# A change to a kernel

A Trainium2 kernel in Tile for eight cores. Each change is traced through the code before it is run; then its result is given, and at the end why.

## The inputs

From the reference program:

~~~python
D_MODEL = 1024
BATCH = 1
SEQ = 512
DEPTH = 2
CHUNK = 64
MEM_LEN = 256
Q_BLOCK = 128
RMS_EPS = 1e-6
NEG_INF = -1e30
FOX_HEAD_DIM = 64
FOX_HEADS = (D_MODEL // 2) // FOX_HEAD_DIM
DIFF_QK_DIM = 64
DIFF_V_DIM = 2 * DIFF_QK_DIM
DIFF_HEADS = (D_MODEL // 2) // DIFF_V_DIM
ATTN_IN_WIDTH = 3 * FOX_HEADS * FOX_HEAD_DIM + FOX_HEADS + DIFF_HEADS * (4 * DIFF_QK_DIM + DIFF_V_DIM)
MLSTM_HEADS = 4
MLSTM_V_DIM = D_MODEL // MLSTM_HEADS
MLSTM_QK_DIM = MLSTM_V_DIM // 2
MLSTM_CONV = 4
MLSTM_IN_WIDTH = 2 * MLSTM_HEADS * MLSTM_QK_DIM + 2 * MLSTM_HEADS * MLSTM_V_DIM + 2 * MLSTM_HEADS
XATTN_HEADS = 4
XATTN_HEAD_DIM = D_MODEL // XATTN_HEADS
D_FF = 256 * math.ceil(8 * D_MODEL / 3 / 256)
FFN_CONV = 3
N_EVEN = (DEPTH + 1) // 2
N_ODD = DEPTH // 2
kernel_name = "fox_diff_mlstm_convffn_hybrid"
~~~

The reference program's inputs, by name, type and shape, before any split over the cores:

~~~text
x: bfloat16 [1, 512, 1024]
mem: bfloat16 [1, 256, 1024]
mix_norm: bfloat16 [2, 1024]
xattn_norm: bfloat16 [2, 1024]
mem_norm: bfloat16 [2, 1024]
ffn_norm: bfloat16 [2, 1024]
attn_w_in: bfloat16 [1, 1024, 3080]
attn_fox_bf: bfloat16 [1, 8]
diff_lq1: bfloat16 [1, 64]
diff_lk1: bfloat16 [1, 64]
diff_lq2: bfloat16 [1, 64]
diff_lk2: bfloat16 [1, 64]
diff_subln: bfloat16 [1, 128]
attn_w_out: bfloat16 [1, 1024, 1024]
mlstm_w_in: bfloat16 [1, 1024, 3080]
mlstm_conv_qk: bfloat16 [1, 4, 1024]
mlstm_b_i: bfloat16 [1, 4]
mlstm_b_f: bfloat16 [1, 4]
mlstm_head_norm: bfloat16 [1, 1024]
mlstm_w_out: bfloat16 [1, 1024, 1024]
xattn_wq: bfloat16 [2, 1024, 1024]
xattn_wkv: bfloat16 [2, 1024, 2048]
xattn_wo: bfloat16 [2, 1024, 1024]
ffn_w_up: bfloat16 [2, 1024, 5632]
ffn_conv_w: bfloat16 [2, 3, 5632]
ffn_conv_b: bfloat16 [2, 5632]
ffn_w_down: bfloat16 [2, 2816, 1024]
final_norm: bfloat16 [1024]
~~~

## The kernel

This version passes the check below. Lines that stand in the diff are not repeated here, as marked.

~~~python
import math
import numpy as np
import concourse.bass as bass
from concourse import mybir
BF = mybir.dt.bfloat16
F32 = mybir.dt.float32
HF = mybir.dt.float16
A = mybir.AluOpType
ACT = mybir.ActivationFunctionType
AX = mybir.AxisListType
G8 = [list(range(8))]
EPS = 1e-6
S = 512
KT = 8
NEG = -1e30
LAM0 = 0.8 - 0.6 * math.exp(0.0)
def input_shard_spec():
    return {"ffn_w_down": (None, ("core_a", "core_b", "hbm"), None)}
def kernel(tc, ins, outs):
    nc = tc.nc
    V, SC, PE, GP, SP = nc.vector, nc.scalar, nc.tensor, nc.gpsimd, nc.sync
    from contextlib import ExitStack
    es = ExitStack()
    with es:
        wp = es.enter_context(tc.sbuf_pool(name="wp", bufs=1))
        wb = es.enter_context(tc.sbuf_pool(name="wb", bufs=3))
        cp = es.enter_context(tc.sbuf_pool(name="cp", bufs=1))
        ap_ = es.enter_context(tc.sbuf_pool(name="acts", bufs=1))
        tp = es.enter_context(tc.sbuf_pool(name="tmp", bufs=2))
# ... lines 30 to 35 stand in the diff
        GP.memset(ident_f[:], 0.0)
        GP.affine_select(out=ident_f[:], in_=ident_f[:], compare_op=A.not_equal, fill=1.0, base=0,
                         pattern=[[-1, 128]], channel_multiplier=1)
        ident = cp.tile([128, 128], BF, name="ident")
        V.tensor_copy(ident[:], ident_f[:])
        ident_h = cp.tile([128, 128], HF, name="ident_h")
        V.tensor_copy(ident_h[:], ident_f[:])
# ... lines 43 to 49 stand in the diff
        V.memset(ones[:], 1.0)
        epsc = cp.tile([128, 1], F32, name="epsc")
        V.memset(epsc[:], EPS)
        l16c = cp.tile([128, 1], F32, name="l16c")
        V.memset(l16c[:], math.log(1.0 / 16))
        l08c = cp.tile([128, 1], F32, name="l08c")
        V.memset(l08c[:], math.log(1.0 - LAM0))
        le2c = cp.tile([128, 1], F32, name="le2c")
        V.memset(le2c[:], math.log(EPS / 2))
        maskF = cp.tile([128, 128], BF, name="maskF")
        GP.memset(maskF[:], 0.0)
        GP.affine_select(out=maskF[:], in_=maskF[:], compare_op=A.is_ge, fill=NEG, base=0,
                         pattern=[[-1, 128]], channel_multiplier=1)
        maskT = cp.tile([128, 128], F32, name="maskT")
        GP.memset(maskT[:], 0.0)
        GP.affine_select(out=maskT[:], in_=maskT[:], compare_op=A.is_ge, fill=NEG, base=0,
                         pattern=[[1, 128]], channel_multiplier=-1)
# ... lines 67 to 99 stand in the diff
        SP.dma_start(out=pack[77:81, :], in_=ins["mlstm_conv_qk"][0, :, bass.ds(512 + hid * 128, 128)])
        SP.dma_start(out=pack[81:82, :], in_=ins["mlstm_head_norm"][:, bass.ds(pid * 128, 128)])
        lamv = cp.tile([128, 4, 64], BF, name="lamv")
        for i, n in enumerate(["diff_lq1", "diff_lk1", "diff_lq2", "diff_lk2"]):
            SP.dma_start(out=lamv[:, i, :], in_=ins[n][0].partition_broadcast(128))
# ... lines 105 to 142 stand in the diff
        load_ffn(0)
        def rstd_small(ss, n, eng=V):
            r = tp.tile([128, 1], F32, name="rs", tag="rs", bufs=8)
# ... lines 146 to 151 stand in the diff
            junk = tp.tile([128, 1024], BF, name="junk", tag="T2", bufs=8)
            SC.activation(junk[:], xb[:, b, :], ACT.Square, accum_out=rss[:, b:b + 1])
            pt = ps([128, 8, 128], BF)
            for k in range(8):
                PE.transpose(pt[:, k, :], xb[:, b, k * 128:(k + 1) * 128], ident[:])
            V.tensor_copy(xT[:, :, b * 128:(b + 1) * 128], pt[:])
        SC.activation(rss[:], rss[:], ACT.Ln, scale=1.0 / 1024, bias=epsc[:])
        SC.activation(rss[:], rss[:], ACT.Exp, scale=-0.5)
        pk_ps = ps([128, 128], BF)
        PE.transpose(pk_ps[:], pack[:], ident[:])
# ... lines 162 to 171 stand in the diff
            z = tp.tile([128, S], F32, name="z", tag="T2", bufs=8)
            V.tensor_scalar(z[:], z_ps[:], bias_ap, None, A.add)
            az = tp.tile([128, S], F32, name="az", tag="T2", bufs=8)
            SC.activation(az[:], z_ps[:], ACT.Abs, bias=bias_ap)
            SC.activation(az[:], az[:], ACT.Exp, scale=-1.0)
            SC.activation(az[:], az[:], ACT.Ln, bias=1.0)
            V.scalar_tensor_tensor(z[:], z[:], 0.0, az[:], A.min, A.subtract)
            Fb = ap_.tile([128, S], F32, name="Fb", tag="Fb")
            V.tensor_tensor_scan(Fb[:], ones[:], z[:], 0.0, A.mult, A.add)
            return Fb
        def proj(lhs_fn, m=128, src=None):
            p = ps([128, S])
# ... lines 184 to 192 stand in the diff
            rcb = tp.tile([128, 128], F32, name="rcb", tag="jk")
            V.tensor_copy(rcb[:], rss[:, b:b + 1].to_broadcast([128, 128]))
# ... lines 195 to 207 stand in the diff
        SC.activation(lz[:], lz[:], ACT.Exp, scale=-1.0)
        SC.activation(lz[:], lz[:], ACT.Ln, bias=1.0)
        V.scalar_tensor_tensor(lz[:], zc[:], 0.0, lz[:], A.min, A.subtract)
        Fps = ps([1, S])
        for b in range(4):
            PE.matmul(Fps[:, b * 128:], lz[:, b:b + 1], tri[:, 0:S - b * 128], start=(b == 0), stop=(b == 3),
                      skip_group_check=True)
        Frow = ap_.tile([1, S], F32, name="Frow")
        SC.copy(Frow[:], Fps[:])
        qkT = []
        for j in range(2):
            p = ps([128, S])
# ... lines 220 to 251 stand in the diff
                PT = tp.tile([128, S], F32, name="PT", tag="T2", bufs=8)
                if h == 0:
# ... lines 254 to 263 stand in the diff
                inc = cc.remote_dma_broadcast_einops(out[:], inp[:], remote_sem=recv, **kw)
                cc.wait_inc(recv, inc, acquire=[out[:]])
        memT = ap_.tile([128, 8, 256], BF, name="memT")
        mss = cp.tile([128, 2], F32, name="mss")
        for b in range(2):
            junk = tp.tile([128, 1024], BF, name="junk", tag="T2", bufs=8)
            SC.activation(junk[:], mem[:, b, :], ACT.Square, accum_out=mss[:, b:b + 1])
            pt = ps([128, 8, 128], BF)
            for k in range(8):
                PE.transpose(pt[:, k, :], mem[:, b, k * 128:(k + 1) * 128], ident[:])
            V.tensor_copy(memT[:, :, b * 128:(b + 1) * 128], pt[:])
        SC.activation(mss[:], mss[:], ACT.Ln, scale=1.0 / 1024, bias=epsc[:])
        SC.activation(mss[:], mss[:], ACT.Exp, scale=-0.5)
        mps = ps([128, 256])
        for b in range(2):
            rcb = tp.tile([128, 128], F32, name="rcb", tag="jk")
            V.tensor_copy(rcb[:], mss[:, b:b + 1].to_broadcast([128, 128]))
            PE.matmul(mps[:, b * 128:(b + 1) * 128], rcb[:], ident_f[:], start=True, stop=True)
        mrb = tp.tile([128, 256], F32, name="mrb", tag="T1", bufs=8)
        SC.copy(mrb[:], mps[:])
        wkl = ap_.tile([128, 8, 128], BF, name="wkl")
# ... lines 285 to 313 stand in the diff
        wif1 = wp.tile([128, 8, 2], BF, name="wif1")
        wslice("mlstm_w_in", 0, 2048 + hid, 1, wif1[:, :, 0:1])
        wslice("mlstm_w_in", 0, 2052 + hid, 1, wif1[:, :, 1:2])
        wslice("mlstm_w_in", 0, hid * 128, 128, mw[:, :, 0:128])
        wslice("mlstm_w_in", 0, 512 + hid * 128, 128, mw[:, :, 128:256])
        wslice("mlstm_w_in", 0, 1024 + pid * 128, 128, mw[:, :, 256:384])
        wslice("mlstm_w_in", 0, 2056 + pid * 128, 128, mw[:, :, 384:512])
        wout1 = big("wout1", ins["mlstm_w_out"][0])
        xwq[1] = big("xwq1", ins["xattn_wq"][1])
        xwo[1] = big("xwo1", ins["xattn_wo"][1])
        load_ffn(1)
        xres = ap_.tile([128, 8, 64], F32, name="xres0", tag="xres", bufs=2)
        pt = ps([128, 8, 64], BF)
        for k in range(8):
            PE.transpose(pt[:, k, :], x_own[:, k * 128:(k + 1) * 128], ident[0:64, 0:64])
        V.tensor_copy(xres[:], pt[:])
        def bc(ap, n=64):
            return ap.unsqueeze(2).to_broadcast([128, 8, n])
        def newres(old, y_ps):
            r = ap_.tile([128, 8, 64], F32, name="xres", tag="xres", bufs=2)
            V.tensor_tensor(r[:], old[:], y_ps[:].rearrange("p (a b) -> p a b", a=8), A.add)
            return r
        def sumsq_rstd(xr, extra=None):
            sq = tp.tile([128, 8, 64], BF, name="sq", tag="T1", bufs=8)
            SC.activation(sq[:], xr[:], ACT.Square)
            p = ps([128, 64])
            for k in range(8):
                PE.matmul(p[:], ones[:, 0:128], sq[:, k, :], start=(k == 0), stop=(k == 7))
            rs = tp.tile([128, 64], F32, name="rsb", tag="rsb")
            SC.activation(rs[:], p[:], ACT.Ln, scale=1.0 / 1024, bias=epsc[:])
            SC.activation(rs[:], rs[:], ACT.Exp, scale=-0.5, bias=l16c[:] if extra else 0.0)
            return rs
        def rsb(rs):
            return rs[:].unsqueeze(1).to_broadcast([128, 8, 64])
        def normed(xr, gain, dt=HF):
            t = tp.tile([128, 8, 64], F32, name="tg", tag="T2", bufs=8)
            V.tensor_tensor(t[:], xr[:], bc(gain), A.mult)
            rs = sumsq_rstd(xr)
            o = tp.tile([128, 8, 64], dt, name="xn", tag="T1", bufs=8)
# ... lines 353 to 382 stand in the diff
            lg = ps([128, 2, 256])
            for hh in range(2):
# ... lines 385 to 391 stand in the diff
            P = tp.tile([128, 2, 256], F32, name="xP", tag="T2", bufs=8)
            Pn = tp.tile([128, 2, 256], HF, name="xPn", tag="T1", bufs=8)
            sm = tp.tile([128, 2], F32, name="sm2", tag="sm2")
            tps = ps([128, 2, 2, 128], HF)
            for hh in range(2):
                SC.activation(P[:, hh, :], lg[:, hh, :], ACT.Exp, bias=nm[:, hh:hh + 1], accum_out=sm[:, hh:hh + 1])
            V.reciprocal(sm[:], sm[:])
            for hh in range(2):
                V.tensor_scalar(Pn[:, hh, :], P[:, hh, :], sm[:, hh:hh + 1], None, A.mult)
                for mt in range(2):
                    PE.transpose(tps[:, hh, mt, :], Pn[:, hh, mt * 128:(mt + 1) * 128], ident_h[:])
            PT = tp.tile([128, 2, 2, 128], HF, name="xPT", tag="T1", bufs=8)
            SC.copy(PT[:, 0], tps[:, 0])
            V.tensor_copy(PT[:, 1], tps[:, 1])
            op = ps([128, 512])
            for h in range(4):
                g, hh = h // 2, h % 2
# ... lines 409 to 415 stand in the diff
            V.tensor_copy(xo[:, 4:8], op[:, 256:512].rearrange("p (a b) -> p a b", a=4))
            yp = ps([128, 512])
            for ot in range(8):
                for k in range(8):
                    PE.matmul(yp[:, ot * 64:(ot + 1) * 64], xwo[l][:, k, ot * 128:(ot + 1) * 128], xo[:, k, :],
                              start=(k == 0), stop=(k == 7))
            return newres(x1, yp)
        def gather_norm(xr, gain):
            xn = normed(xr, gain)
            every = ap_.tile([128, 8, 512], HF, name="every", tag="every")
            exchange(every, xn, repeat="R p k t -> S p R (k t)")
            return every
# ... lines 428 to 440 stand in the diff
                us = []
                for h in range(2):
# ... lines 443 to 456 stand in the diff
                for m in range(3):
                    n = 128 if m < 2 else 96
                    PE.matmul(p[:], wdn[l][0:n, m, ft * 128:(ft + 1) * 128], hT[0:n, m, :], start=(m == 0), stop=(m == 2))
                eng = SC.copy if ft % 2 else V.tensor_copy
                eng(send[:, :, ft, :], p[:].rearrange("p (s t) -> p s t", s=8))
            recv = ap_.tile([128, 8, 512], HF, name="recv", tag="every")
            exchange(recv, send, rearrange="R p S f t -> S p R (f t)")
            yp = ps([128, 512])
            for r in range(8):
                PE.matmul(yp[:], ident[:], recv[:, r, :], start=(r == 0), stop=(r == 7))
            return newres(xr, yp)
        pr = tp.tile([128, 2, 64], F32, name="lampr", tag="lampr")
        V.tensor_tensor(pr[:], lamv[:, 0::2, :], lamv[:, 1::2, :], A.mult)
        ls = tp.tile([128, 2], F32, name="lams", tag="lams")
        V.tensor_reduce(ls[:], pr[:], AX.X, A.add)
        SC.activation(ls[:], ls[:], ACT.Exp)
        lam_init = LAM0
        nlam = cp.tile([128, 1], F32, name="nlam")
        V.tensor_scalar(nlam[:], ls[:, 1:2], ls[:, 0:1], lam_init, A.subtract, A.subtract)
        orc = ap_.tile([128, 8, 2, 64], F32, name="orc", tag="orc")
        exchange(orc, oT, rearrange="R p h (S t) -> S p R h t")
        dd = tp.tile([128, 4, 64], F32, name="dd", tag="T1", bufs=8)
        V.scalar_tensor_tensor(dd[:], orc[:, 1::2, 1, :], nlam[:], orc[:, 0::2, 1, :], A.mult, A.add)
        dsq = tp.tile([128, 4, 64], BF, name="dsq", tag="T1", bufs=8)
        SC.activation(dsq[:], dd[:], ACT.Square)
        dps = ps([128, 256])
        PE.matmul(dps[:], ones[:, 0:128], dsq[:].rearrange("p a b -> p (a b)"), start=True, stop=True)
# ... lines 484 to 501 stand in the diff
        for j in range(2):
            GP.tensor_copy(wif[:, j], wif1[:, :, j:j + 1].to_broadcast([128, 8, 128]))
        ifb_f = cp.tile([128, 2], F32, name="ifb_f")
        V.tensor_copy(ifb_f[:], ifb[:])
        ev1 = gather_norm(x3, g_mix(1))
        xs1 = esrc(ev1)
        f_ps = proj(lambda k: wif[:, 1, k, :], src=xs1)
        Fb = logsig_cumsum(f_ps, ifb_f[:, 1:2], "m")
        i_ps = proj(lambda k: wif[:, 0, k, :], src=xs1)
        ub = ap_.tile([128, S], F32, name="ub", tag="qkT0")
        V.scalar_tensor_tensor(ub[:], i_ps[:], ifb_f[:, 0:1], Fb[:], A.add, A.subtract)
        Mb = ap_.tile([128, S], F32, name="Mb", tag="qkT1")
        V.tensor_tensor_scan(Mb[:], ones[:], ub[:], 0.0, A.mult, A.max)
        ucol = ap_.tile([128, 4], F32, name="ucol")
        for j in range(4):
            jk = tp.tile([128, 128], F32, name="jk", tag="jk")
            V.scalar_tensor_tensor(jk[:], ub[:, j * 128:(j + 1) * 128], 1.0, ident_f[:], A.mult, A.mult,
                                   accum_out=ucol[:, j:j + 1])
        dfl = ap_.tile([128, S], F32, name="dfl", tag="vv")
        V.tensor_tensor(dfl[:], Fb[:], Mb[:], A.add)
        SC.activation(dfl[:], dfl[:], ACT.Exp, scale=-2.0, bias=le2c[:])
        GP.tensor_scalar(dfl[:], dfl[:], 1e18, None, A.min)
        qk = []
        for j in range(2):
            p = proj(lambda k: mw[:, k, j * 128:(j + 1) * 128], src=xs1)
            a = tp.tile([128, S], F32, name="ca", tag="T2", bufs=8)
            w = lambda t: pk[:, 73 + 4 * j + t:74 + 4 * j + t]
            SC.activation(a[:], p[:], ACT.Copy, scale=w(3))
            for t in (2, 1, 0):
                d = 3 - t
                V.scalar_tensor_tensor(a[:, d:], p[:, 0:S - d], w(t), a[:, d:], A.mult, A.add)
            th = tp.tile([128, S], F32, name="th", tag="T2", bufs=8)
            SC.activation(th[:], a[:], ACT.Tanh, scale=0.5)
# ... lines 535 to 540 stand in the diff
        SC.copy(vT[:], p[:])
        p = ps([128, 4, 128], HF)
# ... lines 543 to 554 stand in the diff
        for j in range(4):
            t0 = j * 128
            sp_ = ps([128, S])
            PE.matmul(sp_[:, t0:], qk[1][:, t0:t0 + 128], qk[0][:, t0:], start=True, stop=True)
            E = tp.tile([128, S], F32, name="E", tag="T2", bufs=8)
            md = tp.tile([128, 128], F32, name="md", tag="jk")
            V.tensor_tensor(md[:], maskT[:], Mb[:, t0:t0 + 128], A.subtract)
            SC.activation(E[:, t0:t0 + 128], md[:], ACT.Exp, bias=ucol[:, j:j + 1])
            if j < 3:
                SC.activation(E[:, t0 + 128:], Mb[:, t0 + 128:], ACT.Exp, bias=ucol[:, j:j + 1], scale=-1.0)
            Aj = tp.tile([128, S], BF, name="Aj", tag="T1", bufs=8)
            V.scalar_tensor_tensor(Aj[:, t0:], sp_[:, t0:], qks, E[:, t0:], A.mult, A.mult)
            PE.matmul(num[:, t0:], mv[:, j, :], Aj[:, t0:], start=(j == 0), stop=(j == 3))
            PE.matmul(den[:, t0:], ones[:, 0:128], Aj[:, t0:], start=(j == 0), stop=(j == 3))
        snd = ap_.tile([128, 2, S], BF, name="snd", tag="oT")
        V.tensor_tensor(snd[:, 0, :], num[:], gate[:], A.mult)
        nsq = tp.tile([128, S], BF, name="nsq", tag="T1", bufs=8)
        SC.activation(nsq[:], num[:], ACT.Square)
        d1 = tp.tile([128, S], F32, name="d1", tag="T2", bufs=8)
        SC.activation(d1[:], den[:], ACT.Square, scale=math.sqrt(EPS / 2))
        V.tensor_tensor(d1[:], d1[:], dfl[:], A.max)
        s2 = ps([128, S])
        PE.matmul(s2[:], ones[:, 0:128], nsq[:], start=True, stop=True)
        V.scalar_tensor_tensor(snd[:, 1, :], s2[:], 1.0 / 256, d1[:], A.mult, A.add)
        orc1 = ap_.tile([128, 8, 2, 64], BF, name="orc1", tag="orc")
        exchange(orc1, snd, rearrange="R p h (S t) -> S p R h t")
        hrs = tp.tile([128, 4, 64], F32, name="hrs", tag="T1", bufs=8)
        V.tensor_tensor(hrs[:], orc1[:, 0::2, 1, :], orc1[:, 1::2, 1, :], A.add)
        SC.activation(hrs[:], hrs[:], ACT.Ln)
        SC.activation(hrs[:], hrs[:], ACT.Exp, scale=-0.5)
        hn = tp.tile([128, 4, 2, 64], HF, name="hn", tag="T1", bufs=8)
        for j in range(2):
            V.tensor_tensor(hn[:, :, j, :], orc1[:, j::2, 0, :], hrs[:], A.mult)
        ksrc = [((lambda ot, r=r: wout1[:, r, ot * 128:(ot + 1) * 128]), hn[:, r // 2, r % 2, :]) for r in range(8)]
        x4 = token_local(1, x3, ksrc)
        x5 = ffn(1, x4)
        xf = normed(x5, g_fin)
        pt = ps([64, 8, 128], HF)
        for k in range(8):
            PE.transpose(pt[:, k, :], xf[:, k, :], ident_h[:])
        fo = ap_.tile([64, 1024], BF, name="fo")
        V.tensor_copy(fo[:, 0:512], pt[:, 0:4, :].rearrange("p a b -> p (a b)"))
        SC.copy(fo[:, 512:1024], pt[:, 4:8, :].rearrange("p a b -> p (a b)"))
        fe = wb.tile([64, 8, 1024], BF, name="fe", tag="wbig")
        exchange(fe, fo, repeat="R p f -> S p R f")
        SP.dma_start(out=outs[0][0].rearrange("(r p) f -> p r f", r=8), in_=fe[:])
~~~

## The check

Each version is built for the chip and then run in the instruction-level simulator with its race detector on. The run must end, and the outputs must be finite and agree with the reference within bounds. A version can fail by a data race, a semaphore race, a deadlock, NaN or inf, wrong values, a read of memory that it has not written, or a refusal by the build. The simulator fills memory that was never written with NaN and refuses most reads of bytes that still belong to an earlier tile. Tile gives a tile its slot at its first write; tiles of one tag take their slots in the order in which the code first writes them, while other ready work may be reordered; a deadlock over slots is found when the kernel is built.

## Change 1, to the kernel above

~~~diff
--- before.py
+++ after.py
@@ -30,6 +30,8 @@
         pp = es.enter_context(tc.psum_pool(name="ps", bufs=8))
         pid = nc.partition_id(engines=[mybir.EngineType.SP, mybir.EngineType.Activation, mybir.EngineType.Pool])
         hid = pid // 2
+        par = pid % 2
+        SC.preload_act_table_set("natural_log_exp_and_others")
         def ps(shape, dt=F32):
             return pp.tile(shape, dt, name="ps", tag="ps")
         ident_f = cp.tile([128, 128], F32, name="ident_f")
@@ -43,7 +45,7 @@
         onesr = cp.tile([1, 128], F32, name="onesr")
         V.memset(onesr[:], 1.0)
         tri = cp.tile([128, 512], F32, name="tri")
-        GP.memset(tri[:], -8.0)
+        GP.memset(tri[:], -1.0)
         GP.affine_select(out=tri[:], in_=tri[:], compare_op=A.is_ge, fill=0.0, base=0,
                          pattern=[[1, 512]], channel_multiplier=-1)
         ones = cp.tile([128, 512], BF, name="ones")
@@ -67,33 +69,38 @@
         maskD = cp.tile([128, 128], BF, name="maskD")
         V.memset(maskD[:], 0.0)
         V.memset(maskD[0:64, 64:128], NEG)
+        gpk = cp.tile([8, 128], BF, name="gpk")
+        SP.dma_start(out=gpk[:], in_=ins["mix_norm"][0].rearrange("(k p) -> k p", p=128))
         xb = ap_.tile([128, 4, 1024], BF, name="xb", tag="send")
         for b in range(4):
             SP.dma_start(out=xb[:, b, :], in_=ins["x"][0, b * 128:(b + 1) * 128, :])
         def wslice(name, l, col, n, tile_ap, eng=SP):
             eng.dma_start(out=tile_ap, in_=ins[name][l, :, bass.ds(col, n)].rearrange("(k p) c -> p k c", p=128))
         win = wp.tile([128, 8, 449], BF, name="win", tag="win")
-        wslice("attn_w_in", 0, 1536 + pid, 1, win[:, :, 448:449])
-        wslice("attn_w_in", 0, pid * 64, 64, win[:, :, 0:64])
-        wslice("attn_w_in", 0, 1544 + pid * 64, 64, win[:, :, 64:128])
-        wslice("attn_w_in", 0, 512 + pid * 64, 64, win[:, :, 128:192])
-        wslice("attn_w_in", 0, 2056 + pid * 64, 64, win[:, :, 192:256])
-        wslice("attn_w_in", 0, 1024 + pid * 64, 64, win[:, :, 256:320])
-        wslice("attn_w_in", 0, 2568 + hid * 128, 128, win[:, :, 320:448])
+        for col, n, at in ((1536 + pid, 1, 448), (1024 + pid * 64, 64, 256), (2568 + hid * 128, 128, 320),
+                           (pid * 64, 64, 0), (1544 + pid * 64, 64, 64), (512 + pid * 64, 64, 128),
+                           (2056 + pid * 64, 64, 192)):
+            wslice("attn_w_in", 0, col, n, win[:, :, at:at + n], eng=SC)
         wht = wb.tile([128, 2, 8, 449], HF, name="wht", tag="wbig")
         wkh = wb.tile([128, 2, 8, 256], HF, name="wkh", tag="wbig")
         whh, whlo = wht[:, 0], wht[:, 1].bitcast(BF)
         whl = [whh, whlo]
         foxb = cp.tile([128, 1], BF, name="foxb")
         SP.dma_start(out=foxb[:], in_=ins["attn_fox_bf"][0, bass.ds(pid, 1)].partition_broadcast(128))
-        x_own = ap_.tile([64, 1024], BF, name="x_own", tag="fo")
-        SP.dma_start(out=x_own[:], in_=ins["x"][0, bass.ds(pid * 64, 64), :])
         mem = ap_.tile([128, 2, 1024], BF, name="mem", tag="hT")
         SP.dma_start(out=mem[:], in_=ins["mem"][0].rearrange("(b p) d -> p b d", p=128))
         pack = cp.tile([128, 128], BF, name="pack")
         V.memset(pack[:], 0.0)
-        for i, n in enumerate(["mix_norm", "xattn_norm", "mem_norm", "ffn_norm"]):
+        for i, n in enumerate(["mix_norm", "mem_norm", "xattn_norm", "ffn_norm"]):
             SP.dma_start(out=pack[16 * i:16 * i + 16, :], in_=ins[n].rearrange("l (k p) -> (l k) p", p=128))
+        wkv = []
+        for l in range(2):
+            t = wp.tile([128, 8, 256], BF, name=f"wkv{l}")
+            wslice("xattn_wkv", l, pid * 128, 128, t[:, :, 0:128])
+            wslice("xattn_wkv", l, 1024 + pid * 128, 128, t[:, :, 128:256])
+            wkv.append(t)
+        x_own = ap_.tile([64, 1024], BF, name="x_own", tag="fo")
+        SP.dma_start(out=x_own[:], in_=ins["x"][0, bass.ds(pid * 64, 64), :])
         SP.dma_start(out=pack[64:72, :], in_=ins["final_norm"].rearrange("(k p) -> k p", p=128))
         SP.dma_start(out=pack[72:73, :], in_=ins["diff_subln"][:, :])
         SP.dma_start(out=pack[73:77, :], in_=ins["mlstm_conv_qk"][0, :, bass.ds(hid * 128, 128)])
@@ -105,38 +112,23 @@
         ifb = cp.tile([128, 2], BF, name="ifb")
         SP.dma_start(out=ifb[:, 0:1], in_=ins["mlstm_b_i"][0, bass.ds(hid, 1)].partition_broadcast(128))
         SP.dma_start(out=ifb[:, 1:2], in_=ins["mlstm_b_f"][0, bass.ds(hid, 1)].partition_broadcast(128))
-        wkv = []
+        cpk = cp.tile([16, 384], BF, name="cpk")
+        V.memset(cpk[:], 0.0)
         for l in range(2):
-            t = wp.tile([128, 8, 256], BF, name=f"wkv{l}")
-            wslice("xattn_wkv", l, pid * 128, 128, t[:, :, 0:128])
-            wslice("xattn_wkv", l, 1024 + pid * 128, 128, t[:, :, 128:256])
-            wkv.append(t)
+            for h in range(2):
+                c = h * 2816 + pid * 352
+                SP.dma_start(out=cpk[8 * l + 3 * h:8 * l + 3 * h + 3, 0:352], in_=ins["ffn_conv_w"][l, :, bass.ds(c, 352)])
+                SP.dma_start(out=cpk[8 * l + 6 + h:8 * l + 7 + h, 0:352], in_=ins["ffn_conv_b"][l:l + 1, bass.ds(c, 352)])
         def big(name, src):
             t = wb.tile([128, 8, 1024], BF, name=name, tag="wbig")
             SP.dma_start(out=t[:], in_=src.rearrange("(k p) c -> p k c", p=128))
             return t
-        wo_fox = wb.tile([128, 8, 1024], BF, name="wo_fox", tag="wbig")
-        SP.dma_start(out=wo_fox[0:64], in_=ins["attn_w_out"][0, 0:512, :].rearrange("(k p) c -> p k c", p=64))
-        wo_diff = wp.tile([128, 4, 1024], BF, name="wo_diff")
-        SP.dma_start(out=wo_diff[:], in_=ins["attn_w_out"][0, 512:1024, :].rearrange("(k p) c -> p k c", p=128))
-        xwq, xwo, wup, wdn, cw, cb = [None, None], [None, None], [None, None], [None, None], [None, None], [None, None]
+        wo0 = big("wo0", ins["attn_w_out"][0])
+        xwq, xwo, wup, wdn = [None, None], [None, None], [None, None], [None, None]
         def load_ffn(l):
             wup[l] = wp.tile([128, 8, 704], BF, name=f"wup{l}", tag="wup")
             wslice("ffn_w_up", l, pid * 352, 352, wup[l][:, :, 0:352])
             wslice("ffn_w_up", l, 2816 + pid * 352, 352, wup[l][:, :, 352:704])
-            cw[l] = cp.tile([128, 2, 3, 3], BF, name=f"cw{l}")
-            cb[l] = cp.tile([128, 2, 3], BF, name=f"cb{l}")
-            V.memset(cw[l][:], 0.0)
-            V.memset(cb[l][:], 0.0)
-            for h in range(2):
-                for m in range(3):
-                    n = 128 if m < 2 else 96
-                    SP.dma_start(out=cw[l][0:n, h, m, :],
-                                 in_=ins["ffn_conv_w"][l, :, bass.ds(h * 2816 + pid * 352 + m * 128, n)].rearrange("t p -> p t"),
-                                 allow_slow_non_contiguous=True)
-                    SP.dma_start(out=cb[l][0:n, h, m:m + 1],
-                                 in_=ins["ffn_conv_b"][l, bass.ds(h * 2816 + pid * 352 + m * 128, n)].unsqueeze(1),
-                                 allow_slow_non_contiguous=True)
             wdn[l] = wp.tile([128, 3, 1024], BF, name=f"wdn{l}", tag="wdnn")
             SP.dma_start(out=wdn[l][:, 0:2, :], in_=ins["ffn_w_down"][l, 0:256, :].rearrange("(k p) c -> p k c", p=128))
             SP.dma_start(out=wdn[l][0:96, 2, :], in_=ins["ffn_w_down"][l, 256:352, :])
@@ -146,6 +138,13 @@
             SC.activation(r[:], ss, ACT.Ln, scale=1.0 / n, bias=epsc[:])
             SC.activation(r[:], r[:], ACT.Exp, scale=-0.5)
             return r
+        g0_ps = ps([128, 8], BF)
+        PE.transpose(g0_ps[:], gpk[:], ident[0:8, 0:8])
+        g0 = cp.tile([128, 8], F32, name="g0")
+        V.tensor_copy(g0[:], g0_ps[:])
+        for k in range(8):
+            SC.activation(whh[:, k, :], win[:, k, :], ACT.Copy, scale=g0[:, k:k + 1])
+            V.scalar_tensor_tensor(whlo[:, k, :], win[:, k, :], g0[:, k:k + 1], whh[:, k, :], A.mult, A.subtract)
         xT = ap_.tile([128, 8, 512], BF, name="xT", tag="every")
         rss = cp.tile([128, 4], F32, name="rss")
         for b in range(4):
@@ -162,10 +161,15 @@
         pk = cp.tile([128, 128], F32, name="pk")
         V.tensor_copy(pk[:], pk_ps[:])
         g_mix = lambda l: pk[:, 8 * l:8 * l + 8]
-        g_xat = lambda l: pk[:, 16 + 8 * l:24 + 8 * l]
-        g_mem = lambda l: pk[:, 32 + 8 * l:40 + 8 * l]
+        g_mem = lambda l: pk[:, 16 + 8 * l:24 + 8 * l]
+        g_xat = lambda l: pk[:, 32 + 8 * l:40 + 8 * l]
         g_ffn = lambda l: pk[:, 48 + 8 * l:56 + 8 * l]
         g_fin = pk[:, 64:72]
+        cw_ps = ps([128, 3, 16], BF)
+        for m in range(3):
+            PE.transpose(cw_ps[:, m, :], cpk[:, m * 128:(m + 1) * 128], ident[0:16, 0:16])
+        cwf = cp.tile([128, 3, 16], F32, name="cwf")
+        V.tensor_copy(cwf[:], cw_ps[:])
         foxb_f = cp.tile([128, 1], F32, name="foxb_f")
         V.tensor_copy(foxb_f[:], foxb[:])
         def logsig_cumsum(z_ps, bias_ap, tagp):
@@ -184,9 +188,6 @@
             for k in range(8):
                 PE.matmul(p[0:m, :], lhs_fn(k), src(k), start=(k == 0), stop=(k == 7))
             return p
-        for k in range(8):
-            V.tensor_scalar(whh[:, k, :], win[:, k, :], g_mix(0)[:, k:k + 1], None, A.mult)
-            V.scalar_tensor_tensor(whlo[:, k, :], win[:, k, :], g_mix(0)[:, k:k + 1], whh[:, k, :], A.mult, A.subtract)
         hl = [(e, k) for e in range(2) for k in range(8)]
         rps = ps([128, S])
         for b in range(4):
@@ -195,13 +196,15 @@
             PE.matmul(rps[:, b * 128:(b + 1) * 128], rcb[:], ident_f[:], start=True, stop=True)
         rb = tp.tile([128, S], F32, name="rb", tag="T2", bufs=8)
         SC.copy(rb[:], rps[:])
-        vv = ap_.tile([128, 4, 192], F32, name="vv")
+        vv = ap_.tile([128, 4, 256], F32, name="vv")
+        GP.memset(vv[:, :, 0:128], 0.0)
         zc = cp.tile([128, 4], F32, name="zc")
         for b in range(4):
             p = ps([128, 193])
             for i, (e, k) in enumerate(hl):
                 PE.matmul(p[:], xT[:, k, b * 128:(b + 1) * 128], whl[e][:, k, 256:449], start=(i == 0), stop=(i == 15))
-            SC.activation(vv[:, b, :], p[:, 0:192], ACT.Copy, scale=rss[:, b:b + 1])
+            SC.activation(vv[:, b, bass.ds(par * 64, 64)], p[:, 0:64], ACT.Copy, scale=rss[:, b:b + 1])
+            SC.activation(vv[:, b, 128:256], p[:, 64:192], ACT.Copy, scale=rss[:, b:b + 1])
             V.tensor_scalar(zc[:, b:b + 1], p[:, 192:193], rss[:, b:b + 1], foxb_f[:], A.mult, A.add)
         lz = cp.tile([128, 4], F32, name="lz")
         SC.activation(lz[:], zc[:], ACT.Abs)
@@ -220,32 +223,37 @@
             for i, (e, k) in enumerate(hl):
                 PE.matmul(p[:], whl[e][:, k, j * 128:(j + 1) * 128], xT[:, k, :], start=(i == 0), stop=(i == 15))
             t = ap_.tile([128, S], F32, name=f"qkT{j}")
-            V.tensor_tensor(t[:], p[:], rb[:], A.mult)
+            V.scalar_tensor_tensor(t[:], p[:], 1.0 if j else 0.125, rb[:], A.mult, A.mult)
             qkT.append(t)
         qT, kT = qkT
-        oT = ap_.tile([128, 2, S], F32, name="oT", tag="oT")
-        GP.memset(oT[64:128, 0, :], 0.0)
-        for h in range(2):
-            po = 64 * h
-            msk = maskD if h else maskF
-            dv0, dvn = (64, 128) if h else (0, 64)
-            op = ps([128, S])
-            for i in range(4):
-                n = (i + 1) * 128
+        def attention():
+            oT = ap_.tile([128, 2, S], F32, name="oT", tag="oT")
+            steps = [(i, h) for i in (3, 2, 1, 0) for h in (0, 1)]
+            ops = [ps([128, S]), ps([128, S])]
+            sps, Ps, PTs = {}, {}, {}
+            def logits(i, h):
+                po, n = 64 * h, (i + 1) * 128
                 sp_ = ps([128, S])
                 PE.matmul(sp_[:, 0:n], qT[po:po + 64, i * 128:n], kT[po:po + 64, 0:n], start=True, stop=False)
                 if h == 0:
                     PE.matmul(sp_[:, 0:n], onesr[:], Frow[:, 0:n], start=False, stop=False)
-                PE.matmul(sp_[:, i * 128:n], ident[:], msk[:], start=False, stop=True)
+                PE.matmul(sp_[:, i * 128:n], ident[:], (maskD if h else maskF)[:], start=False, stop=True)
+                sps[i, h] = sp_
+            def softmax(i, h):
+                n = (i + 1) * 128
+                sp_ = sps.pop((i, h))
                 nm = tp.tile([128, 1], F32, name="nm", tag="nm", bufs=4)
                 P = tp.tile([128, S], F32, name="P", tag="T2", bufs=8)
                 sm = tp.tile([128, 1], F32, name="sm", tag="sm", bufs=4)
                 V.tensor_reduce(nm[:], sp_[:, 0:n], AX.X, A.max, negate=True)
-                V.tensor_scalar(nm[:], nm[:], 0.125, None, A.mult)
-                SC.activation(P[:, 0:n], sp_[:, 0:n], ACT.Exp, bias=nm[:], scale=0.125, accum_out=sm[:])
+                SC.activation(P[:, 0:n], sp_[:, 0:n], ACT.Exp, bias=nm[:], accum_out=sm[:])
                 V.reciprocal(sm[:], sm[:])
                 dg = tp.tile([128, 128], F32, name="dg", tag="dg")
                 V.tensor_scalar(dg[:], ident_f[:], sm[:], None, A.mult)
+                Ps[i, h] = (P, dg)
+            def transp(i, h):
+                n = (i + 1) * 128
+                P, dg = Ps.pop((i, h))
                 tps = ps([128, S])
                 for j in range(i + 1):
                     PE.matmul(tps[:, j * 128:(j + 1) * 128], P[:, j * 128:(j + 1) * 128], dg[:], start=True, stop=True)
@@ -254,10 +262,26 @@
                     SC.copy(PT[:, 0:n], tps[:, 0:n])
                 else:
                     V.tensor_copy(PT[:, 0:n], tps[:, 0:n])
+                PTs[i, h] = PT
+            def pv(i, h):
+                PT = PTs.pop((i, h))
                 for j in range(i + 1):
-                    PE.matmul(op[0:dvn, i * 128:n], vv[:, j, dv0:dv0 + dvn], PT[:, j * 128:(j + 1) * 128],
-                              start=(j == 0), stop=(j == i))
-            SC.copy(oT[0:dvn, h, :], op[0:dvn, :])
+                    PE.matmul(ops[h][:, i * 128:(i + 1) * 128], vv[:, j, h * 128:(h + 1) * 128],
+                              PT[:, j * 128:(j + 1) * 128], start=(j == 0), stop=(j == i))
+            with tc.manual_schedule(engines={mybir.EngineType.PE}):
+                for st in steps[:3]:
+                    logits(*st)
+                for n, st in enumerate(steps):
+                    softmax(*st)
+                    transp(*st)
+                    if n:
+                        pv(*steps[n - 1])
+                    if n + 3 < 8:
+                        logits(*steps[n + 3])
+                pv(*steps[-1])
+            SC.copy(oT[:, 0, :], ops[0][:])
+            V.tensor_copy(oT[:, 1, :], ops[1][:])
+            return oT
         def exchange(out, inp, **kw):
             with tc.collective(replica_groups=G8, shared_outs=[out[:]], sems=1) as cc:
                 (recv,) = cc.sems
@@ -285,29 +309,31 @@
         for l in range(2):
             for k in range(8):
                 g = g_mem(l)[:, k:k + 1]
-                V.tensor_scalar(wkh[:, l, k, :], wkv[l][:, k, :], g, None, A.mult)
+                GP.tensor_scalar(wkh[:, l, k, :], wkv[l][:, k, :], g, None, A.mult)
                 if l == 0:
                     V.scalar_tensor_tensor(wkl[:, k, :], wkv[l][:, k, 0:128], g, wkh[:, l, k, 0:128], A.mult, A.subtract)
         kvs = []
         for l in range(2):
-            send_k = tp.tile([128, 256], F32 if l == 0 else HF, name="ksend", tag="ksend", bufs=2)
-            send_v = tp.tile([128, 256], HF, name="vsend", tag="vsend", bufs=2)
+            nk = 512 if l == 0 else 256
+            send = tp.tile([128, nk + 256], HF, name="kvsend", tag="kvsend", bufs=2)
+            send_k = send[:, 0:nk].bitcast(F32) if l == 0 else send[:, 0:nk]
+            send_v = send[:, nk:nk + 256]
             p = ps([128, 256])
             lhs = [wkh[:, l, k, 0:128] for k in range(8)] + ([wkl[:, k, :] for k in range(8)] if l == 0 else [])
             for i, w in enumerate(lhs):
                 PE.matmul(p[:], w, memT[:, i % 8, :], start=(i == 0), stop=(i == len(lhs) - 1))
-            V.tensor_tensor(send_k[:], p[:], mrb[:], A.mult)
+            V.tensor_tensor(send_k, p[:], mrb[:], A.mult)
             p = ps([128, 2, 128])
             for mt in range(2):
                 for k in range(8):
                     PE.matmul(p[:, mt, :], memT[:, k, mt * 128:(mt + 1) * 128], wkh[:, l, k, 128:256],
                               start=(k == 0), stop=(k == 7))
                 SC.activation(send_v[:, mt * 128:(mt + 1) * 128], p[:, mt, :], ACT.Copy, scale=mss[:, mt:mt + 1])
-            kK = ap_.tile([128, 8, 256], F32 if l == 0 else HF, name=f"kK{l}")
-            kV = ap_.tile([128, 8, 256], HF, name=f"kV{l}")
-            exchange(kK, send_k, repeat="R p f -> S p R f")
-            exchange(kV, send_v, repeat="R p f -> S p R f")
-            kvs.append((kK, kV))
+            kv = ap_.tile([128, 8, nk + 256], HF, name=f"kv{l}")
+            exchange(kv, send, repeat="R p f -> S p R f")
+            kvs.append((lambda r, kv=kv, l=l, nk=nk: kv[:, r, 0:nk].bitcast(F32) if l == 0 else kv[:, r, 0:nk],
+                        lambda r, a, b, kv=kv, nk=nk: kv[:, r, nk + a:nk + b]))
+        oT = attention()
         xwq[0] = big("xwq0", ins["xattn_wq"][0])
         xwo[0] = big("xwo0", ins["xattn_wo"][0])
         mw = wp.tile([128, 8, 512], BF, name="mw", tag="win")
@@ -353,30 +379,37 @@
             V.tensor_tensor(o[:], t[:], rsb(rs), A.mult)
             return o
         def token_local(l, xr, ksrc):
-            yp = ps([128, 512])
-            for ot in range(8):
-                for i, (lf, rhs) in enumerate(ksrc):
-                    PE.matmul(yp[:, ot * 64:(ot + 1) * 64], lf(ot), rhs, start=(i == 0), stop=(i == len(ksrc) - 1))
-            x1 = newres(xr, yp)
-            ts = []
+            yps = [ps([128, 4, 64]), ps([128, 4, 64])]
+            for i, (lf, rhs) in enumerate(ksrc):
+                for ot in range(8):
+                    PE.matmul(yps[ot // 4][:, ot % 4, :], lf(ot), rhs, start=(i == 0 and ot % 4 == 0),
+                              stop=(i == len(ksrc) - 1), skip_group_check=True)
+            x1 = ap_.tile([128, 8, 64], F32, name="xres", tag="xres", bufs=2)
             t = tp.tile([128, 8, 64], HF, name="tq", tag="T1", bufs=8)
+            ts = [t]
             if l == 0:
                 tf = tp.tile([128, 8, 64], F32, name="tqf", tag="T2", bufs=8)
-                V.tensor_tensor(tf[:], x1[:], bc(g_xat(l)), A.mult)
-                SC.copy(t[:], tf[:])
                 tl = tp.tile([128, 8, 64], BF, name="tql", tag="T1", bufs=8)
-                V.tensor_tensor(tl[:], tf[:], t[:], A.subtract)
-                ts = [t, tl]
-            else:
-                V.tensor_tensor(t[:], x1[:], bc(g_xat(l)), A.mult)
-                ts = [t]
+                ts.append(tl)
+            for c in range(2):
+                sl = slice(4 * c, 4 * c + 4)
+                V.tensor_tensor(x1[:, sl], xr[:, sl], yps[c][:], A.add)
+                V.tensor_tensor((tf if l == 0 else t)[:, sl], x1[:, sl], g_xat(l)[:, sl].unsqueeze(2).to_broadcast([128, 4, 64]), A.mult)
+                if l == 0:
+                    SC.copy(t[:, sl], tf[:, sl])
+            if l == 0:
+                for c in range(2):
+                    sl = slice(4 * c, 4 * c + 4)
+                    V.tensor_tensor(tl[:, sl], tf[:, sl], t[:, sl], A.subtract)
             rs = sumsq_rstd(x1, 1.0 / 16)
             qp = ps([128, 512])
-            for ot in range(8):
-                for k in range(8):
-                    for t in ts:
-                        PE.matmul(qp[:, ot * 64:(ot + 1) * 64], xwq[l][:, k, ot * 128:(ot + 1) * 128], t[:, k, :],
-                                  start=(k == 0 and t is ts[0]), stop=(k == 7 and t is ts[-1]))
+            for c in range(2):
+                for t in ts:
+                    for k in range(4 * c, 4 * c + 4):
+                        for ot in range(8):
+                            PE.matmul(qp[:, ot * 64:(ot + 1) * 64], xwq[l][:, k, ot * 128:(ot + 1) * 128], t[:, k, :],
+                                      start=(k == 0 and ot == 0 and t is ts[0]), stop=(k == 7 and t is ts[-1]),
+                                      skip_group_check=True)
             xq = tp.tile([128, 8, 64], F32 if l == 0 else HF, name="xq", tag="T2", bufs=8)
             V.tensor_tensor(xq[:], qp[:].rearrange("p (a b) -> p a b", a=8), rsb(rs), A.mult)
             kK, kV = kvs[l]
@@ -385,7 +418,7 @@
                 for g in range(2):
                     h = g * 2 + hh
                     for dt in range(2):
-                        PE.matmul(lg[g * 64:(g + 1) * 64, hh, :], xq[:, h * 2 + dt, :], kK[:, h * 2 + dt, :],
+                        PE.matmul(lg[g * 64:(g + 1) * 64, hh, :], xq[:, h * 2 + dt, :], kK(h * 2 + dt),
                                   start=(dt == 0), stop=(dt == 1))
             nm = tp.tile([128, 2], F32, name="nm2", tag="nm2")
             V.tensor_reduce(nm[:], lg[:], AX.X, A.max, negate=True)
@@ -409,7 +442,7 @@
                 for dt in range(2):
                     r = h * 2 + dt
                     for mt in range(2):
-                        PE.matmul(op[:, r * 64:(r + 1) * 64], kV[:, r, mt * 128:(mt + 1) * 128],
+                        PE.matmul(op[:, r * 64:(r + 1) * 64], kV(r, mt * 128, (mt + 1) * 128),
                                   PT[:, hh, mt, g * 64:(g + 1) * 64], start=(mt == 0), stop=(mt == 1))
             xo = tp.tile([128, 8, 64], HF, name="xo", tag="T1", bufs=8)
             SC.copy(xo[:, 0:4], op[:, 0:256].rearrange("p (a b) -> p a b", a=4))
@@ -428,13 +461,12 @@
         def esrc(every):
             v = every[:].rearrange("p r (k t) -> p r k t", k=8)
             return lambda k: v[:, :, k, :]
+        def ln_table(after):
+            with tc.issue_after(after.ins):
+                SC.preload_act_table_set("natural_log_exp_and_others")
         def ffn(l, xr):
             every = gather_norm(xr, g_ffn(l))
             src = esrc(every)
-            cwf = tp.tile([128, 2, 3, 3], F32, name="cwf", tag="cwf")
-            V.tensor_copy(cwf[:], cw[l][:])
-            cbf = tp.tile([128, 2, 3], F32, name="cbf", tag="cbf")
-            V.tensor_copy(cbf[:], cb[l][:])
             hT = ap_.tile([128, 3, S], HF, name="hT", tag="hT")
             for m in range(3):
                 n = 128 if m < 2 else 96
@@ -443,14 +475,15 @@
                     c0 = h * 352 + m * 128
                     p = proj(lambda k: wup[l][:, k, c0:c0 + n], m=n, src=src)
                     a = tp.tile([128, S], F32, name="ca", tag="T2", bufs=8)
-                    w = lambda t: cwf[0:n, h, m, t:t + 1]
-                    SC.activation(a[0:n, :], p[0:n, :], ACT.Identity, bias=cbf[0:n, h, m:m + 1], scale=w(2))
+                    w = lambda t: cwf[0:n, m, 8 * l + 3 * h + t:8 * l + 3 * h + t + 1]
+                    SC.activation(a[0:n, :], p[0:n, :], ACT.Identity, bias=cwf[0:n, m, 8 * l + 6 + h:8 * l + 7 + h], scale=w(2))
                     V.scalar_tensor_tensor(a[0:n, 1:], p[0:n, 0:S - 1], w(1), a[0:n, 1:], A.mult, A.add)
                     V.scalar_tensor_tensor(a[0:n, 2:], p[0:n, 0:S - 2], w(0), a[0:n, 2:], A.mult, A.add)
                     us.append(a)
                 gl = tp.tile([128, S], F32, name="gl", tag="T2", bufs=8)
-                SC.activation(gl[0:n, :], us[0][0:n, :], ACT.Gelu_apprx_tanh)
+                last = SC.activation(gl[0:n, :], us[0][0:n, :], ACT.Gelu_apprx_tanh)
                 V.tensor_tensor(hT[0:n, m, :], gl[0:n, :], us[1][0:n, :], A.mult)
+            ln_table(last)
             send = ap_.tile([128, 8, 8, 64], HF, name="send", tag="send")
             for ft in range(8):
                 p = ps([128, S])
@@ -484,18 +517,20 @@
         drs = tp.tile([128, 4, 64], F32, name="drs", tag="T1", bufs=8)
         SC.activation(drs[:], dps[:].rearrange("p (a b) -> p a b", a=4), ACT.Ln, scale=1.0 / 128, bias=epsc[:])
         SC.activation(drs[:], drs[:], ACT.Exp, scale=-0.5, bias=l08c[:])
-        fh = tp.tile([64, 8, 64], HF, name="fh", tag="T1", bufs=8)
-        SC.copy(fh[:], orc[0:64, :, 0, :])
-        fl = tp.tile([64, 8, 64], BF, name="fl", tag="T1", bufs=8)
-        V.tensor_tensor(fl[:], orc[0:64, :, 0, :], fh[:], A.subtract)
+        ff = tp.tile([128, 4, 64], F32, name="ff", tag="T1", bufs=8)
+        fh = tp.tile([128, 4, 64], HF, name="fh", tag="T1", bufs=8)
+        fl = tp.tile([128, 4, 64], BF, name="fl", tag="T1", bufs=8)
+        GP.tensor_tensor(ff[:], orc[:, 0::2, 0, :], orc[:, 1::2, 0, :], A.add)
+        GP.tensor_copy(fh[:], ff[:])
+        GP.tensor_tensor(fl[:], ff[:], fh[:], A.subtract)
         dnf = tp.tile([128, 4, 64], F32, name="dnf", tag="T1", bufs=8)
         V.scalar_tensor_tensor(dnf[:], dd[:], pk[:, 72:73], drs[:], A.mult, A.mult)
         dn = tp.tile([128, 4, 64], HF, name="dn", tag="T1", bufs=8)
         V.tensor_copy(dn[:], dnf[:])
         dl = tp.tile([128, 4, 64], BF, name="dl", tag="T1", bufs=8)
         V.tensor_tensor(dl[:], dnf[:], dn[:], A.subtract)
-        ksrc = [((lambda ot, r=r: wo_fox[0:64, r, ot * 128:(ot + 1) * 128]), f[:, r, :]) for r in range(8) for f in (fh, fl)]
-        ksrc += [((lambda ot, r=r: wo_diff[:, r, ot * 128:(ot + 1) * 128]), d[:, r, :]) for r in range(4) for d in (dn, dl)]
+        ksrc = [((lambda ot, r=r: wo0[:, r, ot * 128:(ot + 1) * 128]), f[:, r % 4, :])
+                for r in range(8) for f in ((fh, fl) if r < 4 else (dn, dl))]
         x2 = token_local(0, xres, ksrc)
         x3 = ffn(0, x2)
         wif = wp.tile([128, 2, 8, 128], BF, name="wif", tag="wif")
@@ -535,6 +570,13 @@
             o = ap_.tile([128, S], HF, name=f"mqk{j}")
             V.scalar_tensor_tensor(o[:], th[:], 1.0, a[:], A.add, A.mult)
             qk.append(o)
+        og_ps = proj(lambda k: mw[:, k, 384:512], src=xs1)
+        gate = ap_.tile([128, S], F32, name="gate")
+        last = SC.activation(gate[:], og_ps[:], ACT.Tanh, scale=0.5)
+        hg = cp.tile([128, 1], F32, name="hg")
+        V.tensor_scalar(hg[:], pk[:, 81:82], 0.5, None, A.mult)
+        V.tensor_scalar(gate[:], gate[:], 1.0, hg[:], A.add, A.mult)
+        ln_table(last)
         mv = ap_.tile([128, 4, 128], HF, name="mv", tag="wkl")
         p = proj(lambda k: mw[:, k, 256:384], src=xs1)
         vT = tp.tile([128, S], HF, name="vT", tag="T1", bufs=8)
@@ -543,12 +585,6 @@
         for b in range(4):
             PE.transpose(p[:, b, :], vT[:, b * 128:(b + 1) * 128], ident_h[:])
         SC.copy(mv[:], p[:])
-        og_ps = proj(lambda k: mw[:, k, 384:512], src=xs1)
-        gate = ap_.tile([128, S], F32, name="gate")
-        SC.activation(gate[:], og_ps[:], ACT.Tanh, scale=0.5)
-        hg = cp.tile([128, 1], F32, name="hg")
-        V.tensor_scalar(hg[:], pk[:, 81:82], 0.5, None, A.mult)
-        V.tensor_scalar(gate[:], gate[:], 1.0, hg[:], A.add, A.mult)
         num = ps([128, S])
         den = ps([128, S])
         qks = 0.25 * (128 ** -0.5)
~~~

### Trace

1. Hunks in order.
 - `par = pid % 2`; activation-table preload; `tri` from -8 to -1.
 - `gpk` [8,128] loaded; `win` loads move to the SC queue; pack order becomes mix, mem, xattn, ffn; `wkv` and `x_own` move.
 - `cpk` [16,384] replaces `cw`/`cb`; `wo0` (tag `wbig`) replaces `wo_fox` and `wo_diff`.
 - `g0` is transposed early and `whh`/`whlo` are made from it; `g_mem`/`g_xat` swap; `cwf` [128,3,16].
 - `vv` grows to 256 columns, with a write at `par * 64`; q is scaled by 0.125; attention becomes a pipelined function under `tc.manual_schedule`.
 - `wkh` on GP; one `kvsend`/`kv` exchange per layer instead of two.
 - `token_local` uses two PSUM tiles and new start flags.
 - `ffn` reads `cwf`; `ln_table` added; fox `ff/fh/fl` on GP; `ksrc` over `wo0`; gate block moves up.

2. Scale. Before, exp took `scale=0.125` over q·k + Frow, with `tri` at -8. Now `1.0 if j else 0.125` scales only j=0, which is q (both halves), and `tri` is -1, so Frow is one eighth of the old one. `nm` loses its 0.125 multiply and exp loses its scale. The mask stays at -1e30 on both forms. The logits are the same numbers, so this closes.

3. `win` and `whh`. The tuple offsets 448, 256, 320, 0, 64, 128, 192 pair with the same columns as the removed calls. `pid` is produced for the Activation engine in `nc.partition_id(engines=[...])`, so the SC queue has the register. `g0_ps` is the transpose of `gpk` with `ident[0:8, 0:8]`; result [128,8], copied to F32, gives gain k*128+p at [p,k], which is what `g_mix(0)` held. `whh` is written by SC and then read by V for `whlo`, in code order; the residual is formed against the actual `whh`. The removed V loop has no other producer role.

4. Pack. Rows 16..31 are now mem_norm and `g_mem` reads 16+8l; rows 32..47 are xattn_norm and `g_xat` reads 32+8l. Consistent.

5. Conv weights. D_FF = 2816, 352 per core. l=0: h=0 rows 0-2, h=1 rows 3-5, biases 6 and 7; l=1 the same plus 8. Sixteen rows are filled in columns 0:352, and the memset covers 352:384. `cw_ps` takes three [16,128] transposes of 16 columns, even and aligned, so the 2-byte word pairing does not displace anything. `w(t)` reads 8l+3h+t and the bias 8l+6+h: matches the rows. The last m uses n=96, 256+96=352. Closes.

6. `wbig`, three slots. Code order of first writes: wo0, wht, wkh, xwq0, xwo0, wout1, xwq1, xwo1, fe. Is there a cycle? xwq0 takes wht's slot after the q/k projections, xwo0 takes wkh's after the kv projections, wout1 takes wo0's after `token_local(0)`, xwq1 and xwo1 take the layer-0 ones. No released tile's readers depend on the later load. SBUF falls: `wo_diff` gave 8192 bytes back, `vv` adds 1024, and `kv0`+`kv1` = 12288+8192 equals the old four tiles.

7. `vv`. GP zeroes columns 0:128 for all four b; SC then writes 64 columns at 0 or 64, and 128:256. PE reads 0:128 for h=0 and 128:256 for h=1: all bytes are written. `par` is 0 or 1, so the end is at most 128. How the dependency tracker bounds a register offset is not shown; within the tile any overlap with the memset and the PE reads falls in the same region. Core pid puts its fox head in output rows 64·par, zeros in the other half. `orc[:, 0::2, 0]` + `orc[:, 1::2, 0]` then gives heads 2r and 2r+1 stacked on 128 partitions, which are rows r*128.. of `attn_w_out`. `wo0[:, r]` for r<4 matches `f[:, r % 4]`, and r=4..7 match the diff rows 512+. `oT` is fully written by the two 128-partition copies, so the removed memset is not missed.

8. Attention slots. Steps: (3,0),(3,1),(2,0),...,(0,1). PE order: sp0, sp1, sp2, tps0, sp3, tps1, ops0, sp4, tps2, ops1, sp5. Can eight banks run out? At sp5 the live tiles are ops0, ops1, sp3, sp4, sp5 and tps2: six. Middle trip n=4: pv(step 3) follows transp(4), and PT3 is made from tps3, already issued. Last: `n + 3 < 8` stops logits after step 7, then `pv(*steps[-1])`. T2 first writes alternate P, PT; each PT depends on an earlier PE instruction only. No cycle. In `ops[h]` each 128-column group is finished before the next group's start; the start clears bits in the bank, not data (the Trainium skill's PSUM page), so finished columns survive.

9. kv exchange. `send` for l=0 is 768 halves: 0:512 viewed as 256 F32, 512:768 as V. Reads `kv[:, r, 0:nk].bitcast(F32)` start at r*1536 bytes, 4-byte aligned. Lambdas bind kv, l, nk as defaults, so layer 0 does not read layer 1's tile. Does moving F32 bits as HF risk a NaN finding? The transfer has equal dtype both sides and is no arithmetic; whether the simulator inspects it as halves is not shown. This remains an open risk.

10. GP work. `GP.tensor_scalar` on `wkh`, and `ff/fh/fl`, all have SBUF operands; `orc`, `wkv`, `pk` are SBUF. The GpSimd ban concerns PSUM only. Consecutive Pool ops read the same partitions they wrote, so core-to-core staleness does not arise.

11. `token_local`. `yps[c]`: i=0, ot=0 starts bank one, ot=4 starts bank two. ot=1..3 find bits clear after the start and overwrite; later i add. For `qp`, start occurs only at c=0, first t, k=0, ot=0; ot=1..7 overwrite, and tl and k≥1 add. Could a later write precede the start? At i=0 all eight need the same rhs and weights; in each bank the start is traced first, and Tile keeps two TensorE instructions on one bank of one tile in queue order, in which PE completes matmuls. For `qp`, the start at k=0, ot=0 is likewise traced first. stop falls on k=7 of the last t. Numbers agree.

12. T1, eight slots: dd, dsq, drs, ff, fh, fl, dnf, dn, then dl. dl takes dsq's slot, free after the `dps` matmul. tq and tql come after the rest are read or released. `x1` uses the second `xres` slot, and x2 takes xres0's after both `yps` additions. Closes.

13. Tables and gate. `ln_table(last)` only orders a preload after the last gelu or tanh on SC; a load alters no tensor. The ScalarE page warns that a missing function silently gives wrong values, and states that the back end puts loads before the activations that need them. The gate block reads `mw`, `xs1` and `pk`, all ready before its new place. `cwf` is now an outer name, not rebound in `ffn`.

14. Weighing: no certain fault was met. Riskiest new accesses are the register-offset `vv` write, closed by the memset over 0:128 and `par` ≤ 1, and the HF-typed transfer of F32 bits, closed by the matching `bitcast(F32)` at the reader. The forecast is a pass, with some residue for builder behaviour of the preload and the manual schedule.

Verdict before the run: it passes the check (chance of passing: 77 in 100).

### Result

The version produced NaN or inf.

~~~text
concourse.bass_interp.WorkerFailure: Worker process crashed during simulation: 1 (exit code 1), 3 (exit code 1)
Worker 1 raised bass_rust.NonfiniteError: kvsend_515 has 1043 nan elements, 1.0609944661458335%
(The other workers' errors are in this exception's `raised`, and on stderr.)
~~~

## Trying a fix

Step 9 left this risk open, and step 14 wrongly closed it. `kvsend_515` is 128 x 768 halves. Its 32,768 low F32 halves give about 1,024 NaN patterns at 31/1,000; the message has 1043. An F32 tile carrying V as a finite HF view cures the sender.

~~~diff
--- before.py
+++ after.py
@@ -316,7 +316,8 @@
         for l in range(2):
             nk = 512 if l == 0 else 256
-            send = tp.tile([128, nk + 256], HF, name="kvsend", tag="kvsend", bufs=2)
-            send_k = send[:, 0:nk].bitcast(F32) if l == 0 else send[:, 0:nk]
-            send_v = send[:, nk:nk + 256]
+            kdt, kw = (F32, (nk + 256) // 2) if l == 0 else (HF, nk + 256)
+            send = tp.tile([128, kw], kdt, name="kvsend", tag="kvsend", bufs=2)
+            send_k = send[:, 0:256]
+            send_v = send[:, 256:384].bitcast(HF) if l == 0 else send[:, 256:512]
             p = ps([128, 256])
             lhs = [wkh[:, l, k, 0:128] for k in range(8)] + ([wkl[:, k, :] for k in range(8)] if l == 0 else [])
@@ -330,8 +331,8 @@
                               start=(k == 0), stop=(k == 7))
                 SC.activation(send_v[:, mt * 128:(mt + 1) * 128], p[:, mt, :], ACT.Copy, scale=mss[:, mt:mt + 1])
-            kv = ap_.tile([128, 8, nk + 256], HF, name=f"kv{l}")
+            kv = ap_.tile([128, 8, kw], kdt, name=f"kv{l}")
             exchange(kv, send, repeat="R p f -> S p R f")
-            kvs.append((lambda r, kv=kv, l=l, nk=nk: kv[:, r, 0:nk].bitcast(F32) if l == 0 else kv[:, r, 0:nk],
-                        lambda r, a, b, kv=kv, nk=nk: kv[:, r, nk + a:nk + b]))
+            kvs.append((lambda r, kv=kv: kv[:, r, 0:256],
+                        lambda r, a, b, kv=kv, l=l: kv[:, r, 256 + a // 2:256 + b // 2].bitcast(HF) if l == 0 else kv[:, r, 256 + a:256 + b]))
         oT = attention()
         xwq[0] = big("xwq0", ins["xattn_wq"][0])
~~~

Viewed as F32, a pair of finite halves cannot be NaN or inf, since eight set exponent bits need all five exponent bits of the upper half. The tile sizes stay 1536 and 12288 bytes, and the single exchange per layer remains. New risk lies in the narrowing `bitcast(HF)` on slices. Faults in attention or `token_local`, until now hidden behind the crash, weigh more. Chance of passing: 77 in 100.

The patched version passed the check.

The run confirms that the F32 tile with HF views passes at both ends; it was not run on a chip. The same bytes move through the same single exchange, so the patch mends nothing that a chip would meet: it only quiets the check at the sender. It gives up no part of the change. The `kv` hunks were not tested alone.

## Why change 1 failed

The deciding rule is that a value is tested in the dtype its operand declares. It comes from the message together with the count of NaN patterns, and the passing run agrees. The check likely fired when `exchange(kv, send, ...)` read the tile.

Before the change, `send_k` was itself F32 for l = 0 and had its own exchange.

The Trainium skill's DMA page describes a cast as a transfer whose source and destination dtypes differ; here they are equal, so bits move unchanged.

On a chip no value would be harmed; only the checker objects.

The trace in hindsight. Step 9 reached the right place and then let it go: "whether the simulator inspects it as halves is not shown. This remains an open risk." Step 14 then closed it by "the matching `bitcast(F32)` at the reader". That matching view shows that the reader takes the bits back as F32; it says nothing about a check on the HF-typed operands of the exchange.

The stated check fails a run for NaN or inf. The printed `tp.tile([128, nk + 256], HF` with an F32 view was enough to estimate about 1000 NaN patterns in the low halves, and that estimate was never made.

Step 11 is also loose: `lf(ot)` selects a different weight slice for each ot, though from one tile. Step 12's claim that dl takes dsq's slot is not established by the printed code; the verdict did not depend on it. Step 2's "The logits are the same numbers" does not hold for masked entries, whose exponent argument goes from about an eighth of -1e30 to about -1e30; both give zero after exp, so no output changes.

To carry over. When a change packs fp32 and fp16 data into one tile for an exchange, check what the bytes mean in the dtype the transfer declares: fp32 low halves read as fp16 are NaN about once in 32, whereas finite fp16 pairs read as fp32 are never NaN.
